# Tail after the expert loop: residual summed with the last block's output in PSUM for two tiles, and the final norm reading PSUM

A Trainium2 kernel in raw Bass, reviewed for correctness before it was run.

## The reference

~~~python
import math
import jax, jax.numpy as jnp
from jax import lax
import numpy as np
D_MODEL = 1024
BATCH = 1
SEQ = 256
DEPTH = 1
DEC_BATCH = 1
DEC_SEQ = 64
PAST_LEN = 512
CHUNK = 64
EPS = 1e-6
D_S5 = 512
S5_GROUP = 16
S5_GROUPS = D_S5 // S5_GROUP
S5_STATE = 64
ML_HEADS = 4
ML_HEAD_DIM = 128
D_ML = ML_HEADS * ML_HEAD_DIM
N_EXPERTS = 32
TOP_K = 4
D_FF = 1024
SWIGLU_LIMIT = 7.0
SWIGLU_ALPHA = 1.702
MOE_BLOCK = 128
D_IN = D_S5 + 4 * D_ML + 2 * ML_HEADS + 2 * D_MODEL
kernel_name = 'hybrid_s5_mlstm_moe_stream_step'
def rmsnorm(x, w):
    xf = x.astype(jnp.float32)
    xf = xf * lax.rsqrt(jnp.mean(xf * xf, axis=-1, keepdims=True) + EPS)
    return (xf * w.astype(jnp.float32)).astype(x.dtype)
def _complex_affine_combine(e1, e2):
    a1r, a1i, b1r, b1i = e1
    a2r, a2i, b2r, b2i = e2
    return (a2r * a1r - a2i * a1i,
            a2r * a1i + a2i * a1r,
            a2r * b1r - a2i * b1i + b2r,
            a2r * b1i + a2i * b1r + b2i)
def s5_scan(u, h0_re, h0_im, a_re, a_im, log_dt, b_re, b_im, c_re, c_im, d_skip):
    f32 = jnp.float32
    bsz, L, _ = u.shape
    uf = u.astype(f32).reshape(bsz, L, S5_GROUPS, S5_GROUP)
    ar = a_re.astype(f32)
    ai = a_im.astype(f32)
    dt = jnp.exp(log_dt.astype(f32))[:, None]
    mag = jnp.exp(dt * ar)
    abar_re = mag * jnp.cos(dt * ai)
    abar_im = mag * jnp.sin(dt * ai)
    den = ar * ar + ai * ai
    fr = ((abar_re - 1.0) * ar + abar_im * ai) / den
    fi = (abar_im * ar - (abar_re - 1.0) * ai) / den
    br = b_re.astype(f32)
    bi = b_im.astype(f32)
    bbar_re = fr[..., None] * br - fi[..., None] * bi
    bbar_im = fr[..., None] * bi + fi[..., None] * br
    bu_re = jnp.einsum('blgc,gpc->blgp', uf, bbar_re)
    bu_im = jnp.einsum('blgc,gpc->blgp', uf, bbar_im)
    a_l_re = jnp.broadcast_to(abar_re, bu_re.shape)
    a_l_im = jnp.broadcast_to(abar_im, bu_im.shape)
    p_re, p_im, s_re, s_im = lax.associative_scan(
        _complex_affine_combine, (a_l_re, a_l_im, bu_re, bu_im), axis=1)
    h0r = h0_re.astype(f32)[:, None]
    h0i = h0_im.astype(f32)[:, None]
    h_re = s_re + p_re * h0r - p_im * h0i
    h_im = s_im + p_re * h0i + p_im * h0r
    y = (jnp.einsum('blgp,gcp->blgc', h_re, c_re.astype(f32))
         - jnp.einsum('blgp,gcp->blgc', h_im, c_im.astype(f32)))
    y = y.reshape(bsz, L, D_S5) + d_skip.astype(f32) * uf.reshape(bsz, L, D_S5)
    return y, h_re[:, -1], h_im[:, -1]
def mlstm_chunk(carry, blk):
    C, n, m = carry
    q, k, v, ig, lf = blk
    L = q.shape[2]
    b = jnp.cumsum(lf, axis=-1)
    causal = jnp.tril(jnp.ones((L, L), dtype=bool))
    dmat = jnp.where(causal, b[..., :, None] - b[..., None, :] + ig[..., None, :], -jnp.inf)
    inter = b + m[..., None]
    m_t = jnp.maximum(inter, jnp.max(dmat, axis=-1))
    w_inter = jnp.exp(inter - m_t)
    s = jnp.einsum('bhtd,bhsd->bhts', q, k) * jnp.exp(dmat - m_t[..., None])
    num = jnp.einsum('bhts,bhsd->bhtd', s, v) + w_inter[..., None] * jnp.einsum('bhvk,bhtk->bhtv', C, q)
    den_dot = jnp.sum(s, axis=-1) + w_inter * jnp.einsum('bhk,bhtk->bht', n, q)
    den = jnp.maximum(jnp.abs(den_dot), jnp.exp(-m_t))
    h = num / den[..., None]
    m_new = m_t[..., -1]
    w_end = jnp.exp(b[..., -1:] - b + ig - m_new[..., None])
    decay = jnp.exp(inter[..., -1] - m_new)
    C_new = decay[..., None, None] * C + jnp.einsum('bhs,bhsv,bhsk->bhvk', w_end, v, k)
    n_new = decay[..., None] * n + jnp.einsum('bhs,bhsk->bhk', w_end, k)
    return (C_new, n_new, m_new), h
def mixer(xn, h0_re, h0_im, C0, n0, m0, w_in, b_ig, b_fg, a_re, a_im, log_dt, b_re, b_im,
          c_re, c_im, d_skip, w_s5_glu, ml_gn, w_ml_out, w_out):
    f32 = jnp.float32
    bsz, L, _ = xn.shape
    splits = np.cumsum([D_S5, D_ML, D_ML, D_ML, D_ML, ML_HEADS, ML_HEADS, D_MODEL]).tolist()
    u, q, k, v, o, ig, fg, g_s5, g_ml = jnp.split(jnp.dot(xn, w_in), splits, axis=-1)
    y, hr, hi = s5_scan(u, h0_re, h0_im, a_re, a_im, log_dt, b_re, b_im, c_re, c_im, d_skip)
    glu = jnp.dot(jax.nn.gelu(y), w_s5_glu.astype(f32))
    y_s5 = glu[..., :D_MODEL] * jax.nn.sigmoid(glu[..., D_MODEL:])
    cl = min(CHUNK, L)
    nc = L // cl
    def to_chunks(t):
        return t.astype(f32).reshape(bsz, nc, cl, ML_HEADS, -1).transpose(1, 0, 3, 2, 4)
    qc = to_chunks(q) * (ML_HEAD_DIM ** -0.5)
    kc = to_chunks(k)
    vc = to_chunks(v)
    igc = to_chunks(ig.astype(f32) + b_ig.astype(f32))[..., 0]
    lfc = to_chunks(jax.nn.log_sigmoid(fg.astype(f32) + b_fg.astype(f32)))[..., 0]
    init = (C0.astype(f32), n0.astype(f32), m0.astype(f32))
    (C, n, m), hc = lax.scan(mlstm_chunk, init, (qc, kc, vc, igc, lfc))
    h = hc.transpose(1, 0, 3, 2, 4).reshape(bsz, L, ML_HEADS, ML_HEAD_DIM)
    hcent = h - jnp.mean(h, axis=-1, keepdims=True)
    hn = hcent * lax.rsqrt(jnp.mean(hcent * hcent, axis=-1, keepdims=True) + EPS)
    hn = hn.reshape(bsz, L, D_ML) * ml_gn.astype(f32)
    y_ml = jnp.dot(jax.nn.sigmoid(o.astype(f32)) * hn, w_ml_out.astype(f32))
    mix = jax.nn.sigmoid(g_s5.astype(f32)) * y_s5 + jax.nn.sigmoid(g_ml.astype(f32)) * y_ml
    out = jnp.dot(mix.astype(xn.dtype), w_out)
    return out, (hr, hi, C, n, m)
def moe(x, w_router, b_router, w_gate_up, b_gate_up, w_down, b_down):
    f32 = jnp.float32
    T = x.shape[0]
    logits = jnp.dot(x, w_router).astype(f32) + b_router.astype(f32)
    top_val, top_idx = lax.top_k(logits, TOP_K)
    gates = jax.nn.softmax(top_val, axis=-1)
    M = T * TOP_K
    flat_e = top_idx.reshape(M)
    order = jnp.argsort(flat_e)
    sorted_e = flat_e[order]
    counts = jnp.bincount(flat_e, length=N_EXPERTS)
    padded = (counts + MOE_BLOCK - 1) // MOE_BLOCK * MOE_BLOCK
    starts = jnp.cumsum(counts) - counts
    pends = jnp.cumsum(padded)
    pstarts = pends - padded
    dest_sorted = pstarts[sorted_e] + jnp.arange(M, dtype=jnp.int32) - starts[sorted_e]
    dest = jnp.zeros((M,), jnp.int32).at[order].set(dest_sorted.astype(jnp.int32))
    n_blocks = -(-(M + N_EXPERTS * (MOE_BLOCK - 1)) // MOE_BLOCK)
    buf = jnp.zeros((n_blocks * MOE_BLOCK, x.shape[1]), x.dtype).at[dest].set(jnp.repeat(x, TOP_K, axis=0))
    block_e = jnp.minimum(
        jnp.searchsorted(pends, jnp.arange(n_blocks, dtype=jnp.int32) * MOE_BLOCK, side='right'),
        N_EXPERTS - 1)
    def expert_block(args):
        xb, e = args
        gu = jnp.dot(xb, w_gate_up[e]) + b_gate_up[e]
        g = jnp.minimum(gu[:, :D_FF], SWIGLU_LIMIT)
        up = jnp.clip(gu[:, D_FF:], -SWIGLU_LIMIT, SWIGLU_LIMIT)
        hdn = (up + 1.0) * (g * jax.nn.sigmoid(SWIGLU_ALPHA * g))
        return jnp.dot(hdn, w_down[e]) + b_down[e]
    out_blocks = lax.map(expert_block, (buf.reshape(n_blocks, MOE_BLOCK, -1), block_e))
    out_rows = out_blocks.reshape(n_blocks * MOE_BLOCK, -1)
    y = jnp.einsum('tkd,tk->td', out_rows[dest].reshape(T, TOP_K, -1).astype(f32), gates)
    return y.astype(x.dtype)
def encoder_step(x, states, params):
    s5_re, s5_im, ml_C, ml_n, ml_m = states
    (norm_mix, w_in, b_ig, b_fg, s5_a_re, s5_a_im, s5_log_dt, s5_b_re, s5_b_im, s5_c_re, s5_c_im,
     s5_d, w_s5_glu, ml_gn, w_ml_out, w_out, norm_moe, w_router, b_router, w_gate_up, b_gate_up,
     w_down, b_down, norm_final) = params
    new_re, new_im, new_C, new_n, new_m = [], [], [], [], []
    for l in range(DEPTH):
        mix, (hr, hi, C, n, m) = mixer(
            rmsnorm(x, norm_mix[l]), s5_re[l], s5_im[l], ml_C[l], ml_n[l], ml_m[l],
            w_in[l], b_ig[l], b_fg[l], s5_a_re[l], s5_a_im[l], s5_log_dt[l], s5_b_re[l], s5_b_im[l],
            s5_c_re[l], s5_c_im[l], s5_d[l], w_s5_glu[l], ml_gn[l], w_ml_out[l], w_out[l])
        x = x + mix
        bsz, L, _ = x.shape
        ff = moe(rmsnorm(x, norm_moe[l]).reshape(bsz * L, D_MODEL), w_router[l], b_router[l],
                 w_gate_up[l], b_gate_up[l], w_down[l], b_down[l])
        x = x + ff.reshape(bsz, L, D_MODEL)
        new_re.append(hr)
        new_im.append(hi)
        new_C.append(C)
        new_n.append(n)
        new_m.append(m)
    y = rmsnorm(x, norm_final)
    return y, (jnp.stack(new_re), jnp.stack(new_im), jnp.stack(new_C), jnp.stack(new_n), jnp.stack(new_m))
def setup_inputs(seed: int = 0) -> dict:
    key = jax.random.key(seed)
    ks = jax.random.split(key, 32)
    f32 = jnp.float32
    def nrm(k, shape, scale):
        return jax.random.normal(k, shape, f32) * scale
    n_idx = jnp.arange(S5_STATE, dtype=f32)
    s5_shape = (DEPTH, S5_GROUPS, S5_STATE)
    return {
        'x_prompt': nrm(ks[0], (BATCH, SEQ, D_MODEL), 1.0),
        'x_sample': nrm(ks[1], (DEC_BATCH, DEC_SEQ, D_MODEL), 1.0),
        'state_s5_re': nrm(ks[2], (DEPTH, DEC_BATCH, S5_GROUPS, S5_STATE), 0.1),
        'state_s5_im': nrm(ks[3], (DEPTH, DEC_BATCH, S5_GROUPS, S5_STATE), 0.1),
        'state_ml_C': nrm(ks[4], (DEPTH, DEC_BATCH, ML_HEADS, ML_HEAD_DIM, ML_HEAD_DIM), 0.1),
        'state_ml_n': nrm(ks[5], (DEPTH, DEC_BATCH, ML_HEADS, ML_HEAD_DIM), 0.1),
        'state_ml_m': jax.random.uniform(ks[6], (DEPTH, DEC_BATCH, ML_HEADS), f32, 0.0, 4.0),
        'norm_mix': 1.0 + nrm(ks[7], (DEPTH, D_MODEL), 0.01),
        'w_in': nrm(ks[8], (DEPTH, D_MODEL, D_IN), D_MODEL ** -0.5),
        'b_ig': nrm(ks[9], (DEPTH, ML_HEADS), 0.1) - 1.0,
        'b_fg': jnp.linspace(3.0, 6.0, ML_HEADS, dtype=f32) + nrm(ks[10], (DEPTH, ML_HEADS), 0.1),
        's5_a_re': -0.5 + nrm(ks[11], s5_shape, 0.01),
        's5_a_im': math.pi * n_idx + nrm(ks[12], s5_shape, 0.01),
        's5_log_dt': jax.random.uniform(ks[13], (DEPTH, S5_GROUPS), f32, math.log(1e-3), math.log(1e-1)),
        's5_b_re': nrm(ks[14], (DEPTH, S5_GROUPS, S5_STATE, S5_GROUP), (2 * S5_GROUP) ** -0.5),
        's5_b_im': nrm(ks[15], (DEPTH, S5_GROUPS, S5_STATE, S5_GROUP), (2 * S5_GROUP) ** -0.5),
        's5_c_re': nrm(ks[16], (DEPTH, S5_GROUPS, S5_GROUP, S5_STATE), (2 * S5_STATE) ** -0.5),
        's5_c_im': nrm(ks[17], (DEPTH, S5_GROUPS, S5_GROUP, S5_STATE), (2 * S5_STATE) ** -0.5),
        's5_d': nrm(ks[18], (DEPTH, D_S5), 1.0),
        'w_s5_glu': nrm(ks[19], (DEPTH, D_S5, 2 * D_MODEL), D_S5 ** -0.5),
        'ml_gn': 1.0 + nrm(ks[20], (DEPTH, D_ML), 0.01),
        'w_ml_out': nrm(ks[21], (DEPTH, D_ML, D_MODEL), D_ML ** -0.5),
        'w_out': nrm(ks[22], (DEPTH, D_MODEL, D_MODEL), D_MODEL ** -0.5),
        'norm_moe': 1.0 + nrm(ks[23], (DEPTH, D_MODEL), 0.01),
        'w_router': nrm(ks[24], (DEPTH, D_MODEL, N_EXPERTS), D_MODEL ** -0.5),
        'b_router': nrm(ks[25], (DEPTH, N_EXPERTS), 0.01),
        'w_gate_up': nrm(ks[26], (DEPTH, N_EXPERTS, D_MODEL, 2 * D_FF), D_MODEL ** -0.5),
        'b_gate_up': nrm(ks[27], (DEPTH, N_EXPERTS, 2 * D_FF), 0.01),
        'w_down': nrm(ks[28], (DEPTH, N_EXPERTS, D_FF, D_MODEL), D_FF ** -0.5),
        'b_down': nrm(ks[29], (DEPTH, N_EXPERTS, D_MODEL), 0.01),
        'norm_final': 1.0 + nrm(ks[30], (D_MODEL,), 0.01),
    }
def reference(x_prompt, x_sample, state_s5_re, state_s5_im, state_ml_C, state_ml_n, state_ml_m,
              norm_mix, w_in, b_ig, b_fg, s5_a_re, s5_a_im, s5_log_dt, s5_b_re, s5_b_im,
              s5_c_re, s5_c_im, s5_d, w_s5_glu, ml_gn, w_ml_out, w_out, norm_moe, w_router,
              b_router, w_gate_up, b_gate_up, w_down, b_down, norm_final):
    params = (norm_mix, w_in, b_ig, b_fg, s5_a_re, s5_a_im, s5_log_dt, s5_b_re, s5_b_im, s5_c_re,
              s5_c_im, s5_d, w_s5_glu, ml_gn, w_ml_out, w_out, norm_moe, w_router, b_router,
              w_gate_up, b_gate_up, w_down, b_down, norm_final)
    bp = x_prompt.shape[0]
    f32 = jnp.float32
    zero_states = (jnp.zeros((DEPTH, bp, S5_GROUPS, S5_STATE), f32),
                   jnp.zeros((DEPTH, bp, S5_GROUPS, S5_STATE), f32),
                   jnp.zeros((DEPTH, bp, ML_HEADS, ML_HEAD_DIM, ML_HEAD_DIM), f32),
                   jnp.zeros((DEPTH, bp, ML_HEADS, ML_HEAD_DIM), f32),
                   jnp.zeros((DEPTH, bp, ML_HEADS), f32))
    y_prompt, (p_re, p_im, p_C, p_n, p_m) = encoder_step(x_prompt, zero_states, params)
    y_sample, (s_re, s_im, s_C, s_n, s_m) = encoder_step(
        x_sample, (state_s5_re, state_s5_im, state_ml_C, state_ml_n, state_ml_m), params)
    return (y_prompt, y_sample, p_re, p_im, p_C, p_n, p_m, s_re, s_im, s_C, s_n, s_m)
_drawn_inputs = setup_inputs
def setup_inputs(seed=0):
    import zlib
    import numpy as np
    out = dict(_drawn_inputs(seed))
    spreads = {}
    factors = {'s5_a_re': 4.318, 'b_gate_up': 8.0, 'b_down': 8.0, 'norm_final': 5.538}
    for name, (base, spread) in spreads.items():
        noise = np.random.default_rng([zlib.crc32(name.encode()), seed]).standard_normal(out[name].shape)
        drawn = base * np.exp(spread * noise) if base else spread * noise
        out[name] = __import__('jax').numpy.asarray(drawn.astype(out[name].dtype))
    for name, factor in factors.items():
        out[name] = (out[name] * factor).astype(out[name].dtype)
    return out
~~~

## The kernel before

This version passed the check below.

Parts that the change does not touch are left out, as marked.

~~~python
from contextlib import ExitStack
import numpy as np
import concourse.bass as bass
from concourse import mybir
P = 128
ALU = mybir.AluOpType
ACT = mybir.ActivationFunctionType
AX_X = mybir.AxisListType.X
F32 = mybir.dt.float32
BF16 = mybir.dt.bfloat16
I32 = mybir.dt.int32
U32 = mybir.dt.uint32
D = 1024
DK = D // P
TP, TS = 256, 64
T = TP + TS
TILES = [(0, 128), (128, 128), (256, 64)]
CH = 64
NC = T // CH
NCP = TP // CH
DS5, S5G, S5C, S5P = 512, 32, 16, 64
NJ = S5G * S5P // P
H, HD = 4, 128
NE, TOPK, FF = 32, 4, 1024
FK = FF // P
SLOT = 64
MAXB = -(-T // SLOT)
EPS = 1e-6
LIMIT, ALPHA = 7.0, 1.702
D_IN = DS5 + 4 * H * HD + 2 * H + 2 * D
GATE0 = DS5 + 4 * H * HD
TWO_PI = 6.283185307179586
# ... lines 33 to 35 left out
PI_IN = 3.1415925
TO_TURNS = 1.0 / TWO_PI
ROUND = 1.5 * 2 ** 23
C_ID, C_TRI, C_ONE, C_SLOT, C_EXP = 0, 128, 256, 384, 512
C_KEEP = 544
C_CAUSAL, C_PAR, C_HEAD, C_SEG = 544, 608, 610, 1122
C_PAIR = C_SEG + T
C_GSUM = C_PAIR + 2 * P
C_ALL = C_GSUM + 36
CHUNK = 2048
WIDE = 2 * CHUNK
RING = 8
GU_CHUNKS, DN_CHUNKS = DK // 2, FK // 4
CHUNKS = GU_CHUNKS + DN_CHUNKS
TURN = 4
HH = 6
# ... lines 52 to 74 left out
def hybrid_stream_step(nc, a, out):
    with ExitStack() as ctx:
        def sb(name, shape, dt=F32):
            return ctx.enter_context(nc.sbuf_tensor(name, shape, dt))
        sems = {}
        def S(name):
            if name not in sems:
                sems[name] = ctx.enter_context(nc.semaphore(name))
            return sems[name]
        class Order:
            def __init__(self, eng, name):
                self.eng, self.sem, self.count = eng, S(name), 0
            def start(self, ins):
                self.count += 1
                ins.then_inc(self.sem, 1)
            def wait(self):
                self.eng.wait_ge(self.sem, self.count)
            def __call__(self, ins):
                self.start(ins)
                self.wait()
        FIRST = CHUNKS * WIDE
        big = sb("big", [P, FIRST + 3 * DK * T + 4 * T])
# ... lines 97 to 109 left out
        psum = ctx.enter_context(nc.psum_tensor("psum", [P, 8, 512], F32))
        PJ = [psum[:, 0], psum[:, 1], psum[:, 4], psum[:, 5]]
        GB, UB, DB, HB, XB, PTB, CB = 0, 1, 2, 3, 4, 5, 6
        XT = (2, 6, 4)
        LAST = (CB, GB, DB)
        ident = cst[:, C_ID:C_ID + P]
        ones = cst[:, C_ONE:C_ONE + P]
        def flat(t):
            n = len(t.shape)
            if n == 2:
# ... lines 120 to 128 left out
        DEC_AT = 64
# ... lines 130 to 143 left out
        WORK = r.at
# ... lines 145 to 148 left out
        WORK_END = r.at
# ... lines 150 to 163 left out
        BGS = 5
        NB = (2 * FF + D) // 4
# ... lines 166 to 203 left out
        PARTS = [(q, i) for i in range(2) for q in range(3)] + [(0, 2), (2, 2)]
# ... lines 205 to 254 left out
        G_IN, G_GLU, G_ML, G_OUT = 0, 18, 22, 24
        T_GLU, T_ML, T_OUT = 36, 52, 60
        T_FOUR = 36
        def bank(j):
            return PJ[j % 2] if j < T_FOUR else PJ[j % 4]
        SETUP_B, SETUP_C, SETUP_STATE = 1, 2, 3
        S5_SLOT = (7, 8, 9, 11, 12, 13, 15, 16, 17, 19, 20, 21, 23, 24, 25, 27)
        CH_SLOT, TURN_SLOT = (30, 31, 32, 33, 34), (31, 32, 33, 34, 35)
# ... lines 263 to 307 left out
        def _(sp):
            for i, (t0, n) in enumerate(TILES):
                sp.dma_start(acc[0:n, i, :], x_rows[i]).then_inc(S(f"x_landed{i}"), 16)
            sp.dma_start(cst[:, :], a["consts"][:, 0:C_KEEP]).then_inc(S("cst_landed"), 16)
            sp.dma_start(vecs[0:8, :], a["norm_mix"][0].rearrange("(k p) -> k p", p=P)).then_inc(S("vecs_landed"), 16)
            sp.dma_start(vecs[8:12, :], a["s5_d"][0].rearrange("(k p) -> k p", p=P)).then_inc(S("vecs_landed"), 16)
            sp.dma_start(vecs[12:16, :], a["ml_gn"][0].rearrange("(k p) -> k p", p=P)).then_inc(S("vecs_landed"), 16)
            for g, dmas in enumerate(groups):
# ... lines 316 to 344 left out
                if g == 23:
# ... lines 346 to 348 left out
                    for i, (t0, n) in enumerate(TILES):
                        sp.dma_start(acc[0:n, i, :], x_rows[i]).then_inc(S("res_landed"), 16)
                    sp.dma_start(nmb, a["norm_moe"][0:1, :].to_broadcast([P, D])).then_inc(S("res_landed"), 16)
                if g == 25:
# ... lines 353 to 363 left out
            sp.wait_ge(S("xm_ready"), 3)
            sp.dma_start(nfb, a["norm_final"].rearrange("(a d) -> a d", a=1).to_broadcast([P, D])).then_inc(S("nfb_landed"), 16)
            sp.wait_ge(S("parts_ready"), 3)
            sp.wait_ge(S("mid_ready"), 4)
# ... lines 368 to 370 left out
            sp.wait_ge(S("cum_ready"), 1)
            def load_expert(turn_, r, peeled=False):
                e = turn_ * TURN + r
                if r != 1 or not peeled:
# ... lines 375 to 387 left out
            for i, (t0, n) in enumerate(TILES):
                sp.wait_ge(S("y_ready"), i + 1)
                sp.dma_start(y_rows[i], acc[0:n, i, :]).then_inc(S("y_stored"), 16)
            sp.wait_ge(S("y_stored"), 48)
        @block.tensor
        def _(pe):
# ... lines 394 to 436 left out
            def gate_sum(_):
                pe.wait_ge(S("gpart_ready"), 1)
                c = C_GSUM - C_KEEP
                pe.matmul(psum[0:36, 5, 0:T], cst2[:, c:c + 36], gpart, start=True, stop=True).then_inc(S("gate_mm"), 1)
            def state_in(_):
                pe.wait_ge(S("c0_landed"), 32)
# ... lines 443 to 676 left out
            def combine(g, i):
                t0, n = TILES[i]
                if i == 0:
                    pe.wait_ge(S("osb_ready"), g + 1)
                    pe.wait_ge(S("pt_ready"), g + 1)
                pe.wait_ge(S("added"), 6 * g + (2 * i + 2))
                pe.sem_inc(S("combine_go"), 1)
                for hf in range(2):
                    s64 = slice(SLOT * hf, SLOT * hf + SLOT)
                    mm = pe.matmul(psum[0:n, CB + hf, :], pt[s64, t0:t0 + n], osb[s64, :], start=True, stop=True)
                mm.then_inc(S("combined"), 1)
            pe.wait_ge(S("sel_ready"), 3)
            pe.wait_ge(S("parts_ready"), 3)
# ... lines 690 to 694 left out
            def expert(turn_, r):
                e = turn_ * TURN + r
                first = pe.value_load(cum[0:1, bass.ds(e, 1)], min_val=0, max_val=NE * MAXB)
                end = pe.value_load(cum[0:1, bass.ds(e + 1, 1)], min_val=1, max_val=NE * MAXB)
                with pe.Fori(first, end) as g:
                    pe.wait_ge(S("gu_read"), 2 * g + 2)
                    pe.wait_ge(S("xe_ready"), g + 1)
                    for c in range(GU_CHUNKS):
                        pe.wait_ge(S(f"w_landed{slot(r, c)}"), 16 * loads(turn_, r, c))
                        for k in range(2):
                            for gu in range(2):
                                for hf in range(2):
                                    base = slot(r, c) * WIDE + k * CHUNK + gu * FF + hf * 512
                                    mm = pe.matmul(psum[SLOT * hf:SLOT * hf + SLOT, GB + gu, :], xeT[:, GU_CHUNKS * k + c, :], big[:, base:base + 512],
                                                   start=(c + k == 0), stop=(c == GU_CHUNKS - 1 and k == 1), skip_group_check=True)
                                if c == GU_CHUNKS - 1 and k == 1 and gu == 0:
                                    mm.then_inc(S("gate_done"), 1)
                            if c == GU_CHUNKS - 1 and k == 0:
                                pe.wait_ge(S("csel_ready"), g + 1)
                                for gu in range(2):
                                    for hf in range(2):
                                        base = gu * FF + hf * 512
                                        pe.matmul(psum[SLOT * hf:SLOT * hf + SLOT, GB + gu, :], csel, bgu3[0:3 * NE, base:base + 512],
                                                  start=False, stop=False, skip_group_check=True)
                        mm.then_inc(S("chunks_used"), 1)
                        if c < 3:
                            combine(g, c)
                    pe.wait_ge(S("pw_ready"), g + 1)
                    for i, (t0, n) in enumerate(TILES):
                        mm = turn(psum[:, PTB, t0:t0 + n], pw[0:n, i, :], n)
                    mm.then_inc(S("pt_done"), 1)
                    gather(g + 1)
                    pe.wait_ge(S("hm_ready"), g + 1)
                    pe.wait_ge(S("lo_ready"), g + 1)
                    for m in range(4):
                        mm = turn(psum[:, (HB, UB)[m // 2], m % 2 * P:(m % 2 + 1) * P], hm[:, :, m], P)
                        if m % 2 == 1:
                            mm.then_inc(S("turned"), 1)
                    for hf in range(2):
                        mm = pe.matmul(psum[SLOT * hf:SLOT * hf + SLOT, DB, :], csel, bd3[:, hf * 512:(hf + 1) * 512],
                                       start=True, stop=False, skip_group_check=True)
                    mm.then_inc(S("csel_used"), 1)
                    for c in range(DN_CHUNKS):
                        k_down = slot(r, GU_CHUNKS + c)
                        pe.wait_ge(S(f"w_landed{k_down}"), 16 * loads(turn_, r, GU_CHUNKS + c))
                        for m in range(4):
                            if c == 0 and m == 0:
                                pe.wait_ge(S("lo_ready"), g + 2)
                            if c == 0 and m == 2:
                                pe.wait_ge(S("hi_copied"), g + 2)
                            for hf in range(2):
                                base = k_down * WIDE + m * D + hf * 512
                                mm = pe.matmul(psum[SLOT * hf:SLOT * hf + SLOT, DB, :], hT[:, m, c, :], big[:, base:base + 512],
                                               start=False, stop=(c == DN_CHUNKS - 1 and m == 3), skip_group_check=True)
                        mm.then_inc(S("chunks_used"), 1)
            with pe.Fori(0, NE // TURN) as turn_:
                for r in range(TURN):
                    expert(turn_, r)
            blocks = pe.value_load(cum[0:1, NE:NE + 1], min_val=1, max_val=NE * MAXB)
            pe.wait_ge(S("osb_ready"), blocks + 1)
            pe.wait_ge(S("pt_ready"), blocks + 1)
            pe.wait_ge(S("added"), 6 * blocks + 2)
            pe.sem_inc(S("combine_go"), 1)
            for i, (t0, n) in enumerate(TILES):
                for hf in range(2):
                    s64 = slice(SLOT * hf, SLOT * hf + SLOT)
                    mm = pe.matmul(psum[0:n, LAST[i] + hf, :], pt[s64, t0:t0 + n], osb[s64, :], start=True, stop=True)
                mm.then_inc(S("combined"), 1)
        @block.scalar
        def _(act):
            do = Order(act, "act_order")
            def deviation(i, n, k):
                act.wait_ge(S("ss"), 3 * k + i + 1)
                nc.scalar.activation(st[0:n, 6 + i:7 + i], st[0:n, i:i + 1], ACT.Sqrt, bias=st[0:n, 13:14], scale=1.0 / D).then_inc(S("rms"), 1)
            nc.scalar.preload_act_table(ACT.Sqrt)
            for i, (t0, n) in enumerate(TILES):
                act.wait_ge(S(f"x_landed{i}"), 16)
                nc.scalar.activation(xn[0:n, i, :], acc[0:n, i, :], ACT.Square, accum_out=st[0:n, i:i + 1]).then_inc(S("ss"), 1)
                if i == 0:
                    act.wait_ge(S("eps_set"), 1)
                deviation(i, n, 0)
            act.wait_ge(S("prm_landed"), 80)
            nc.scalar.activation(prm[:, LDT, 2:4], prm[:, LDT, 0:2], ACT.Exp).then_inc(S("factors"), 1)
            act.wait_ge(S("angles"), 1)
            nc.scalar.activation(prm[:, MAG, :], prm[:, X0, :], ACT.Exp).then_inc(S("factors"), 1)
            act.wait_ge(S("angles"), 2)
            nc.scalar.activation(prm[:, SIN, :], prm[:, RED, :], ACT.Sin).then_inc(S("factors"), 1)
            nc.scalar.activation(prm[:, COS, :], prm[:, X2, :], ACT.Sin).then_inc(S("factors"), 1)
            def evac(j, dst, func=ACT.Copy, scale=1.0):
                act.wait_ge(S("pj_done"), j + 1)
                nc.scalar.activation(dst, bank(j)[:, 0:T], func, scale=scale).then_inc(S(f"pj_free{j % 2}"), 1)
            def publish(j, name):
                act.wait_ge(S("pj_free0"), j // 2 + 1)
                act.wait_ge(S("pj_free1"), (j + 1) // 2)
                act.sem_inc(S(name), 1)
            def gate_part(_):
                act.wait_ge(S("gate_mm"), 1)
                nc.scalar.copy(gpart, psum[:, 5, 0:T]).then_inc(S("gpart_ready"), 1)
            def gate_sum(_):
                act.wait_ge(S("gate_mm"), 2)
                act.wait_ge(S("bcol_landed"), 48)
                do(nc.scalar.activation(rows[R_IG], psum[0:H, 5, 0:T], ACT.Identity, bias=bcol[0:H, 0:1]))
                do(nc.scalar.activation(rows[R_LF], psum[32:32 + H, 5, 0:T], ACT.Identity, bias=bcol[32:32 + H, 0:1]))
                act.sem_inc(S("gate_rows"), 1)
            def softplus(_):
                act.wait_ge(S("fabs"), 1)
                do(nc.scalar.activation(rows[R_A], rows[R_B], ACT.Exp, scale=-1.0))
                nc.scalar.activation(rows[R_AL], rows[R_A], ACT.Ln, bias=1.0).then_inc(S("softplus"), 1)
            def sines(q):
                js = slice(4 * q, 4 * q + 4)
                act.wait_ge(S("turns"), min(q, 1) + 1)
                sine = nc.scalar.activation
# ... lines 807 to 817 left out
            def c_matrix(_):
                act.wait_ge(S("setup_turned"), SETUP_C)
                do(nc.scalar.copy(flat(ctt[:, 0]), psum[:, 6, :]))
                nc.scalar.mul(flat(ctt[:, 1]), psum[:, 7, :], -1.0).then_inc(S("setup_read"), 1)
            def b_matrix(_):
                act.wait_ge(S("setup_turned"), SETUP_B)
                do(nc.scalar.copy(flat(btz[:, 0]), psum[:, 6, :]))
                do(nc.scalar.copy(flat(btz[64:128, 1]), psum[0:64, 7, :]))
                do(nc.scalar.copy(flat(btz[0:64, 1]), psum[64:128, 7, :]))
                act.sem_inc(S("setup_read"), 1)
            def row_factors(_):
# ... lines 829 to 831 left out
            def row_columns(_):
                act.wait_ge(S("cols_mm"), 1)
                do(nc.scalar.copy(wcol[:, 0:2], cut(psum[:, 5, 0:2 * NC * 2], 2, NC, 2)))
                do(nc.scalar.activation(wcol[:, 2], cut(psum[:, 5, 2 * NC * 2:3 * NC * 2], NC, 2), ACT.Exp, scale=-1.0))
                nc.scalar.copy(flat(dec), psum[:, 5, DEC_AT:DEC_AT + H * NC]).then_inc(S("cols_ready"), 1)
            def decay_exp(a_):
                act.wait_ge(S("dm_read"), a_ + 1)
# ... lines 839 to 846 left out
            def states_out(s):
                act.wait_ge(S("co_done"), s + 1)
                nc.scalar.copy(flat(stage[s][0]), psum[:, 6, :]).then_inc(S("co_read"), 1)
                nc.scalar.copy(stage[s][1], psum[0:H, 7, 0:P]).then_inc(S("co_read"), 1)
                act.wait_ge(S("co_read"), 2 * s + 2)
# ... lines 852 to 929 left out
            for q in range(3):
                r32 = slice(q * NE, (q + 1) * NE)
                nc.scalar.copy(sel[r32], ident[r32, r32][:, :, None].to_broadcast([NE, NE, SLOT])).then_inc(S("sel_ready"), 1)
            def middle(i, n):
                act.wait_ge(S("rest"), i + 1)
                nc.scalar.copy(parts[0:n, 1, i, :], xm[i][0:n, :]).then_inc(S("mid_ready"), 1)
                if n < P:
                    nc.scalar.copy(parts[n:P, 0, i, :], xm[i][0:n, :]).then_inc(S("mid_ready"), 1)
            def root_table():
                do(nc.scalar.activation(st[0:1, 12:13], ones[0:1, 0:1], ACT.Sqrt))
            root_table()
            def root(i):
                n = TILES[i][1]
                act.wait_ge(S("x1_ready"), i + 1)
                nc.scalar.activation(rest[0:n, i, :], acc[0:n, i, :], ACT.Square, accum_out=st[0:n, i:i + 1]).then_inc(S("ss"), 1)
                deviation(i, n, 1)
            root(0)
            for i, (t0, n) in enumerate(TILES):
                if i == 1:
                    root(1)
                    root(2)
                act.wait_ge(S("xm_ready"), i + 1)
                nc.scalar.copy(parts[0:n, 0, i, :], xm[i][0:n, :]).then_inc(S("hi_ready"), 1)
                if i > 0:
                    middle(i - 1, P)
            middle(2, TS)
            for i, (t0, n) in enumerate(TILES):
                act.wait_ge(S("top_ready"), i + 1)
                _, t8, _, f8 = top[i]
                nc.scalar.activation(f8[:, 4:8], t8[:, 0:4], ACT.Exp, bias=f8[:, 8:9], accum_out=f8[:, 9:10]).then_inc(S("top_exp"), 1)
            act.wait_ge(S("cum_ready"), 1)
            nc.scalar.preload_act_table(ACT.Sigmoid)
            with act.Fori(0, NE) as e:
                first = act.value_load(cum[0:1, bass.ds(e, 1)], min_val=0, max_val=NE * MAXB)
                end = act.value_load(cum[0:1, bass.ds(e + 1, 1)], min_val=1, max_val=NE * MAXB)
                with act.Fori(first, end) as g:
                    act.wait_ge(S("gu_read"), 2 * g + 3)
                    nc.scalar.activation(sg, gm, ACT.Sigmoid, scale=ALPHA).then_inc(S("sg_ready"), 1)
                    act.wait_ge(S("turned"), 2 * g + 1)
                    nc.scalar.activation(flat(hT[:, 0:2]), psum[:, HB, 0:2 * P], ACT.Copy).then_inc(S("lo_ready"), 1)
                    act.wait_ge(S("chunks_used"), CHUNKS * g + 2 * CHUNKS)
                    act.wait_ge(S("combined"), 3 * g + 3)
                    nc.scalar.activation(osb, psum[:, DB, :], ACT.Copy).then_inc(S("osb_ready"), 1)
            root_table()
            for i, (t0, n) in enumerate(TILES):
                act.wait_ge(S("acc_ready"), i + 1)
                nc.scalar.activation(square2[0:n, i, :], acc[0:n, i, :], ACT.Square, accum_out=st[0:n, i:i + 1]).then_inc(S("ss"), 1)
                deviation(i, n, 2)
            act.wait_ge(S("states_stored"), 160)
        @block.gpsimd
        def _(pool):
            do = Order(pool, "pool_order")
            nc.gpsimd.memset(wg, 0.0).then_inc(S("wg_zero"), 1)
            nc.gpsimd.memset(bpad, 0.0).then_inc(S("bpad_zero"), 1)
            pool.wait_ge(S("cnat_landed"), 32)
            pool.wait_ge(S("cst2_landed"), 16)
            for k in range(2):
                for par in range(2):
                    c = C_PAR - C_KEEP + par
                    do(nc.gpsimd.tensor_scalar(cpad[:, k, :, par, :], cnat[:, k], cst2[:, c:c + 1], None, ALU.mult))
            pool.sem_inc(S("cpad_ready"), 1)
            pool.wait_ge(S("xnT_ready"), 3)
            nc.gpsimd.memset(vn[:, :, :, HD:HD + 1], 1.0).then_inc(S("vn_ones"), 1)
            def s5_in(j):
                b, o = j % 2, j % HH
                C, Sn = ct[:, j, :], sn[:, j, :]
                if j % 4 == 0:
                    pool.wait_ge(S("sines"), 5 * (j // 4 + 1))
                pool.wait_ge(S("g_ready"), j + 1)
                if j >= HH:
                    pool.wait_ge(S("y_done"), (j - HH) // 4 + 1)
                    pool.wait_ge(S("fin_ready"), j - HH + 1)
                tt = nc.gpsimd.tensor_tensor
                do.start(tt(ptmp[:, 0, :], Sn, zz[:, b, 1, :], ALU.mult))
                do.start(tt(hh[:, o, 0, :], C, zz[:, b, 0, :], ALU.mult))
                do.start(tt(ptmp[:, 1, :], Sn, zz[:, b, 0, :], ALU.mult))
                do(tt(hh[:, o, 1, :], C, zz[:, b, 1, :], ALU.mult))
                do(tt(hh[:, o, 0, :], hh[:, o, 0, :], ptmp[:, 0, :], ALU.subtract))
                tt(hh[:, o, 1, :], hh[:, o, 1, :], ptmp[:, 1, :], ALU.add).then_inc(S("h_ready"), 1)
                pool.wait_ge(S("h_ready"), j + 1)
            def chunk(c):
                if c == 0:
                    pool.wait_ge(S("kv_ready"), 2)
                    pool.wait_ge(S("vn_ones"), 1)
                    pool.wait_ge(S("cols_ready"), 1)
                    pool.wait_ge(S("y_done"), 4)
                else:
                    pool.wait_ge(S("u_done"), c)
                nc.gpsimd.tensor_tensor(vw, vn[:, c], wcol[:, 1, c, :][:, :, None].to_broadcast([P, 2, HD + 1]),
# ... lines 1019 to 1029 left out
            pool.sem_inc(S("zeros_set"), 1)
            for name, n in (("cur_set", 1), ("added", 2), ("gu_read", 2), ("lo_ready", 1), ("hi_copied", 1), ("gathered", 1),
                            ("pt_done", 1), ("pool_pw", 3), ("csel_used", 1), ("chunks_used", CHUNKS)):
                pool.sem_inc(S(name), n)
            pool.wait_ge(S("ss"), 6)
            pool.wait_ge(S("group_used"), 28)
            do(nc.gpsimd.memset(pt, 0.0))
            pool.sem_inc(S("osb_ready"), 1)
            pool.sem_inc(S("pt_ready"), 1)
            pool.wait_ge(S("cum_ready"), 1)
            with pool.Fori(0, NE) as e:
# ... lines 1041 to 1045 left out
                with pool.Fori(first, end) as g:
# ... lines 1047 to 1050 left out
                    for i in range(3):
                        ts(pb[:, i, :], cst[:, C_SLOT:C_SLOT + SLOT], cur[:, i:i + 1], None, ALU.is_equal).then_inc(S("pool_p"), 1)
                    pool.wait_ge(S("pool_p"), 3 * g + 3)
                    pool.sem_inc(S("p_ready"), 1)
# ... lines 1055 to 1069 left out
                    pool.sem_inc(S("pw_ready"), 1)
                    ts(cur[:, 0:3], cur[:, 0:3], float(SLOT), None, ALU.subtract).then_inc(S("cur_set"), 1)
            pool.sem_inc(S("p_ready"), 1)
        @block.vector
        def _(dve):
# ... lines 1075 to 1080 left out
            def scaled(i):
                n = TILES[i][1]
                inv = inverse_rms(i, n, 0)
                v.tensor_scalar(xn[0:n, i, :], acc[0:n, i, :], inv, None, ALU.mult).then_inc(S("xn_ready"), 1)
            v.memset(st[:, 13:14], EPS).then_inc(S("eps_set"), 1)
            scaled(0)
            scaled(1)
# ... lines 1088 to 1130 left out
            def s5_columns(_):
                dve.wait_ge(S("prmT"), 1)
                v.tensor_copy(flat(pcol), psum[:, 2, 0:6 * NJ]).then_inc(S("pcol_ready"), 1)
                dve.wait_ge(S("pcol_ready"), 1)
                dve.wait_ge(S("bnat_landed"), 32)
# ... lines 1136 to 1162 left out
            def gate_abs(_):
                dve.wait_ge(S("gate_rows"), 1)
                R = rows
                v.scalar_tensor_tensor(out=R[R_B], in0=R[R_LF], scalar=-1.0, in1=R[R_LF], op0=ALU.mult, op1=ALU.max).then_inc(S("fabs"), 1)
            def gate_scan(_):
                R = rows
# ... lines 1169 to 1186 left out
            def s5_in(j):
# ... lines 1188 to 1197 left out
                v.tensor_tensor(zz[:, b, 1, :], C, bi, ALU.mult).then_inc(S("bu_read"), 1)
                do.wait()
                do.start(v.tensor_tensor(zz[:, b, 0, :], zz[:, b, 0, :], dtmp[:, 0, :], ALU.add))
                dve.wait_ge(S("bu_read"), j + 1)
                do(v.tensor_tensor(zz[:, b, 1, :], zz[:, b, 1, :], dtmp[:, 1, :], ALU.subtract))
                for k in range(2):
# ... lines 1204 to 1206 left out
                    do.start(v.tensor_tensor_scan(zs, mag.to_broadcast([P, TS]), zs, pcol[:, M_H0R + k, j:j + 1], ALU.mult, ALU.add))
                do.wait()
                dve.sem_inc(S("g_ready"), 1)
            def s5_out(t):
# ... lines 1211 to 1214 left out
            def weigh(a_):
                dve.wait_ge(S("sc_done"), a_ + 1)
                dve.wait_ge(S("wt_ready"), a_ + 1)
                v.tensor_tensor(flat(wt[:, a_]), psum[:, 6 + a_, 0:T], flat(wt[:, a_]), ALU.mult).then_inc(S("st_ready"), 1)
            def pairs(ap):
                return ap.rearrange("p (b h) v -> p b h v", b=2)
            def banks(b, n):
                return psum[0:n, b:b + 2, 0:2 * (HD + 1)].rearrange("p b (h v) -> p b h v", h=2)
            def chunk(c):
# ... lines 1224 to 1227 left out
                else:
                    old = cn[:, c % 2] if c < NCP else cn0
                    for h in range(H):
                        do.start(v.scalar_tensor_tensor(out=new[:, h, :], in0=old[:, h, :], scalar=dec[:, h, c:c + 1],
                                                        in1=psum[:, 6 + h // 2, (h % 2) * 129:(h % 2) * 129 + 129],
                                                        op0=ALU.mult, op1=ALU.add))
                    do.wait()
                dve.sem_inc(S("cn_ready"), 1)
                dve.wait_ge(S("a_done"), c + 1)
# ... lines 1237 to 1243 left out
                for hp in range(2):
# ... lines 1245 to 1248 left out
                    else:
                        do.start(v.tensor_tensor(num[r64], num[r64], inner, ALU.add))
                do.wait()
                dve.sem_inc(S("num_read"), 1)
                d2 = den[:, 0:2]
# ... lines 1254 to 1259 left out
                for a_ in range(2):
                    do.start(v.bn_stats(bns[:, a_, :], hn[:, a_, :]))
                do.wait()
                for a_ in range(2):
                    do.start(v.bn_aggr(mv[:, a_, :], bns[:, a_, :]))
                do.wait()
                v.tensor_scalar(d2, mv[:, :, 1], EPS, None, ALU.add).then_inc(S("var_ready"), 1)
                dve.wait_ge(S("std_ready"), c + 1)
                s2 = den[:, 2:4]
                do(v.reciprocal(s2, s2))
                for a_ in range(2):
                    do.start(v.tensor_scalar(hn[:, a_, :], hn[:, a_, :], mv[:, a_, 0:1], s2[:, a_:a_ + 1], ALU.subtract, ALU.mult))
                do.wait()
                dve.sem_inc(S("hn_ready"), 1)
            def turn(c):
                dve.wait_ge(S("hT_done"), c + 1)
                for h in range(H):
                    o = oT[:, h, c * CH:(c + 1) * CH]
                    at = (h % 2) * P + (h // 2) * CH
                    do.start(v.scalar_tensor_tensor(out=o, in0=psum[:, 5, at:at + CH], scalar=vc[:, 12 + h:13 + h],
                                                    in1=o, op0=ALU.mult, op1=ALU.mult))
                do.wait()
                dve.sem_inc(S("hT_read"), 1)
            steps = dict(s5_columns=s5_columns, turns=turns, gate_abs=gate_abs, gate_scan=gate_scan, decay_matrix=decay_matrix,
# ... lines 1284 to 1315 left out
            def turned_rows(i):
                t0, n = TILES[i]
                dve.wait_ge(S("xmT"), i + 1)
                src = cut(flat(psum[:, XT[i]:XT[i] + 2, :]), DK, P)[:, :, 0:n]
                v.tensor_copy(xnT[:, :, t0:t0 + n], src).then_inc(S("xmT_ready"), 1)
            def residual(gg, i):
                n = TILES[i][1]
# ... lines 1323 to 1358 left out
            for group in ((0,), (1, 2)):
                if group == (1, 2):
                    first_rest(2)
                for i in group:
                    n, lg, t8, i8, f8 = of(i)
                    dve.wait_ge(S("logits"), i + 1)
                    do.start(v.tensor_tensor(lg, psum[0:n, i, 0:NE], brt[0:n, :], ALU.add))
                do.wait()
                for i in group:
                    n, lg, t8, i8, f8 = of(i)
                    do.start(v.max(t8, lg))
                do.wait()
                for i in group:
                    n, lg, t8, i8, f8 = of(i)
                    do.start(v.max_index(i8, t8, lg))
                do.wait()
                for i in group:
                    n, lg, t8, i8, f8 = of(i)
                    do.start(v.tensor_copy(f8[:, 0:TOPK], i8[:, 0:TOPK]))
                do.wait()
                for k in range(TOPK):
                    for i in group:
                        n, lg, t8, i8, f8 = of(i)
                        m = msk[0:n, i, :]
                        if k == 0:
                            do.start(v.tensor_scalar(m, exps[0:n, :], f8[:, 0:1], None, ALU.is_equal))
                        else:
                            do.start(v.scalar_tensor_tensor(out=m, in0=exps[0:n, :], scalar=f8[:, k:k + 1], in1=m,
                                                            op0=ALU.is_equal, op1=ALU.add))
                    do.wait()
                dve.sem_inc(S("mask_ready"), len(group))
                for i in group:
# ... lines 1391 to 1397 left out
            cnt = psum[0:1, 3, 0:NE]
            do(v.tensor_scalar(cumf[:, 0, 1:], cnt, float(SLOT), 1.0, ALU.is_gt, ALU.add))
            for b in range(2, MAXB):
                do(v.scalar_tensor_tensor(out=cumf[:, (b - 1) % 2, 1:], in0=cnt, scalar=float(b * SLOT), in1=cumf[:, b % 2, 1:],
                                          op0=ALU.is_gt, op1=ALU.add))
            do(v.tensor_tensor_scan(cumf[:, 2, 1:], ones[0:1, 0:NE], cumf[:, (MAXB - 2) % 2, 1:], 0.0, ALU.mult, ALU.add))
            do(v.tensor_copy(cum[:, :], cumf[:, 2, :]))
            dve.sem_inc(S("cum_ready"), 1)
            last_rest(1)
            last_rest(2)
            for i, (t0, n) in enumerate(TILES):
                n, lg, t8, i8, f8 = of(i)
                dve.wait_ge(S("top_exp"), i + 1)
                do(v.reciprocal(f8[:, 10:11], f8[:, 9:10]))
                do(v.tensor_scalar(f8[:, 11:15], f8[:, 4:8], f8[:, 10:11], None, ALU.mult))
                for k in range(TOPK):
                    dst = tk[0:n, :] if k else lg
                    do(v.tensor_scalar(dst, exps[0:n, :], f8[:, k:k + 1], f8[:, 11 + k:12 + k], ALU.is_equal, ALU.mult))
                    if k:
                        do(v.tensor_tensor(lg if k < TOPK - 1 else tab[0:n, :, 3 + i], lg, tk[0:n, :], ALU.add))
            dve.sem_inc(S("gates_tab"), 1)
            def x_columns(g):
                dve.wait_ge(S("gathered"), g + 2)
                v.tensor_copy(flat(xeT), psum[:, XB, :]).then_inc(S("xe_ready"), 1)
            def add(g, i):
                n = TILES[i][1]
                dve.wait_ge(S("combined"), 3 * g + (i + 1))
                for hf in range(2):
                    x = acc[0:n, i, hf * 512:(hf + 1) * 512]
                    v.tensor_tensor(x, x, psum[0:n, CB + hf, :], ALU.add).then_inc(S("added"), 1)
            x_columns(0)
            with dve.Fori(0, NE) as e:
                first = dve.value_load(cum[0:1, bass.ds(e, 1)], min_val=0, max_val=NE * MAXB)
                end = dve.value_load(cum[0:1, bass.ds(e + 1, 1)], min_val=1, max_val=NE * MAXB)
                with dve.Fori(first, end) as g:
                    for i in range(3):
                        add(g, i)
                    dve.wait_ge(S("gate_done"), g + 1)
                    v.tensor_scalar(gm, psum[:, GB, :], LIMIT, None, ALU.min).then_inc(S("gu_read"), 1)
                    dve.wait_ge(S("chunks_used"), CHUNKS * g + (CHUNKS + GU_CHUNKS))
                    v.tensor_scalar(um, psum[:, UB, :], LIMIT, -LIMIT, ALU.min, ALU.max).then_inc(S("gu_read"), 1)
                    dve.wait_ge(S("sg_ready"), g + 1)
                    v.tensor_tensor(sg, gm, sg, ALU.mult).then_inc(S("swished"), 1)
                    dve.wait_ge(S("swished"), g + 1)
                    dve.wait_ge(S("gu_read"), 2 * g + 4)
                    v.scalar_tensor_tensor(out=flat(hm), in0=um, scalar=1.0, in1=sg, op0=ALU.add, op1=ALU.mult).then_inc(S("hm_ready"), 1)
                    dve.wait_ge(S("pt_done"), g + 2)
                    v.tensor_copy(pt, psum[:, PTB, 0:T]).then_inc(S("pt_ready"), 1)
                    x_columns(g + 1)
                    dve.wait_ge(S("turned"), 2 * g + 2)
                    v.tensor_copy(flat(hT[:, 2:4]), psum[:, UB, 0:2 * P]).then_inc(S("hi_copied"), 1)
            blocks = dve.value_load(cum[0:1, NE:NE + 1], min_val=1, max_val=NE * MAXB)
            dve.wait_ge(S("nfb_landed"), 16)
            def last_adds(i):
                n = TILES[i][1]
                dve.wait_ge(S("combined"), 3 * blocks + (i + 1))
                for hf in range(2):
                    x = acc[0:n, i, hf * 512:(hf + 1) * 512]
                    v.tensor_tensor(x, x, psum[0:n, LAST[i] + hf, :], ALU.add).then_inc(S("added"), 1)
                dve.wait_ge(S("added"), 6 * blocks + (2 * i + 4))
                dve.sem_inc(S("acc_ready"), 1)
            for i in range(3):
                last_adds(i)
            for i, (t0, n) in enumerate(TILES):
                inv = inverse_rms(i, n, 2)
                v.scalar_tensor_tensor(out=acc[0:n, i, :], in0=acc[0:n, i, :], scalar=inv, in1=nfb[0:n, :],
                                       op0=ALU.mult, op1=ALU.mult).then_inc(S("y_ready"), 1)
_INS = ["x_prompt", "x_sample", "state_s5_re", "state_s5_im", "state_ml_C", "state_ml_n", "state_ml_m",
        "norm_mix", "w_in", "b_ig", "b_fg", "s5_a_re", "s5_a_im", "s5_log_dt", "s5_b_re", "s5_b_im",
        "s5_c_re", "s5_c_im", "s5_d", "w_s5_glu", "ml_gn", "w_ml_out", "w_out", "norm_moe", "w_router",
        "b_router", "w_gate_up", "b_gate_up", "w_down", "b_down", "norm_final"]
_STATES = [(1, 1, S5G, S5P), (1, 1, S5G, S5P), (1, 1, H, HD, HD), (1, 1, H, HD), (1, 1, H)]
_OUTS = [(1, TP, D), (1, TS, D)] + _STATES + _STATES
def kernel(**inputs):
    import numpy as _np
    import concourse.bacc as _bacc
    from concourse import mybir as _mybir
    from concourse.bass_utils import run_bass_kernel_spmd as _run
    nc = _bacc.Bacc("TRN2", target_bir_lowering=False, num_devices=1)
    arrays, args = {}, {}
    for name in _INS + ["consts"]:
        x = shape_constants() if name == "consts" else _np.ascontiguousarray(inputs[name])
        arrays[f"in_{name}_dram"] = x
        args[name] = nc.dram_tensor(f"in_{name}_dram", x.shape, _mybir.dt.from_np(x.dtype), kind="ExternalInput").ap()
    outs = [nc.dram_tensor(f"out_{i}_dram", s, F32, kind="ExternalOutput").ap() for i, s in enumerate(_OUTS)]
    hybrid_stream_step(nc, args, outs)
    r = _run(nc, [arrays], core_ids=[0])
    return tuple(r.results[0][f"out_{i}_dram"] for i in range(len(_OUTS)))
~~~

## The change

The tail after the last expert block is shortened. For token tiles 0 and 2, the TensorEngine streams the residual `acc` through an identity matrix into the PSUM banks and then accumulates the last block's weighted output on top, so VectorE no longer adds them. ScalarE's Square and VectorE's final normalisation read those sums straight from PSUM. Tile 1 keeps the VectorE add, which runs in parallel, and tile 0's identity matmuls are issued before the waits on `osb` and `pt`.

~~~diff
--- before.py
+++ after.py
@@ -750,17 +750,30 @@
             with pe.Fori(0, NE // TURN) as turn_:
                 for r in range(TURN):
                     expert(turn_, r)
             blocks = pe.value_load(cum[0:1, NE:NE + 1], min_val=1, max_val=NE * MAXB)
+            pe.wait_ge(S("added"), 6 * blocks + 2)
+            pe.sem_inc(S("combine_go"), 1)
+            def stream(i):
+                t0, n = TILES[i]
+                for hf in range(2):
+                    pe.matmul(psum[0:n, LAST[i] + hf, :], ident[0:n, 0:n], acc[0:n, i, hf * 512:(hf + 1) * 512],
+                              start=True, stop=False, skip_group_check=True)
+            def weighted(i):
+                t0, n = TILES[i]
+                for hf in range(2):
+                    s64 = slice(SLOT * hf, SLOT * hf + SLOT)
+                    mm = pe.matmul(psum[0:n, LAST[i] + hf, :], pt[s64, t0:t0 + n], osb[s64, :], start=(i == 1), stop=True,
+                                   skip_group_check=True)
+                mm.then_inc(S("sums"), 1)
+            stream(0)
             pe.wait_ge(S("osb_ready"), blocks + 1)
             pe.wait_ge(S("pt_ready"), blocks + 1)
-            pe.wait_ge(S("added"), 6 * blocks + 2)
             pe.sem_inc(S("combine_go"), 1)
-            for i, (t0, n) in enumerate(TILES):
-                for hf in range(2):
-                    s64 = slice(SLOT * hf, SLOT * hf + SLOT)
-                    mm = pe.matmul(psum[0:n, LAST[i] + hf, :], pt[s64, t0:t0 + n], osb[s64, :], start=True, stop=True)
-                mm.then_inc(S("combined"), 1)
+            weighted(0)
+            weighted(1)
+            stream(2)
+            weighted(2)
         @block.scalar
         def _(act):
             do = Order(act, "act_order")
             def deviation(i, n, k):
@@ -971,10 +984,15 @@
                     act.wait_ge(S("combined"), 3 * g + 3)
                     nc.scalar.activation(osb, psum[:, DB, :], ACT.Copy).then_inc(S("osb_ready"), 1)
             root_table()
             for i, (t0, n) in enumerate(TILES):
-                act.wait_ge(S("acc_ready"), i + 1)
-                nc.scalar.activation(square2[0:n, i, :], acc[0:n, i, :], ACT.Square, accum_out=st[0:n, i:i + 1]).then_inc(S("ss"), 1)
+                if i == 1:
+                    act.wait_ge(S("acc_ready"), 1)
+                    x = cut(acc[0:n, i, :], 2, 512)
+                else:
+                    act.wait_ge(S("sums"), i + 1)
+                    x = psum[0:n, LAST[i]:LAST[i] + 2, :]
+                nc.scalar.activation(cut(square2[0:n, i, :], 2, 512), x, ACT.Square, accum_out=st[0:n, i:i + 1]).then_inc(S("ss"), 1)
                 deviation(i, n, 2)
             act.wait_ge(S("states_stored"), 160)
         @block.gpsimd
         def _(pool):
@@ -1445,23 +1463,21 @@
                     v.tensor_copy(pt, psum[:, PTB, 0:T]).then_inc(S("pt_ready"), 1)
                     x_columns(g + 1)
                     dve.wait_ge(S("turned"), 2 * g + 2)
                     v.tensor_copy(flat(hT[:, 2:4]), psum[:, UB, 0:2 * P]).then_inc(S("hi_copied"), 1)
-            blocks = dve.value_load(cum[0:1, NE:NE + 1], min_val=1, max_val=NE * MAXB)
             dve.wait_ge(S("nfb_landed"), 16)
-            def last_adds(i):
-                n = TILES[i][1]
-                dve.wait_ge(S("combined"), 3 * blocks + (i + 1))
-                for hf in range(2):
-                    x = acc[0:n, i, hf * 512:(hf + 1) * 512]
-                    v.tensor_tensor(x, x, psum[0:n, LAST[i] + hf, :], ALU.add).then_inc(S("added"), 1)
-                dve.wait_ge(S("added"), 6 * blocks + (2 * i + 4))
-                dve.sem_inc(S("acc_ready"), 1)
-            for i in range(3):
-                last_adds(i)
+            dve.wait_ge(S("sums"), 2)
+            for hf in range(2):
+                x = acc[:, 1, hf * 512:(hf + 1) * 512]
+                do.start(v.tensor_tensor(x, x, psum[:, LAST[1] + hf, :], ALU.add))
+            do.wait()
+            dve.sem_inc(S("acc_ready"), 1)
             for i, (t0, n) in enumerate(TILES):
                 inv = inverse_rms(i, n, 2)
-                v.scalar_tensor_tensor(out=acc[0:n, i, :], in0=acc[0:n, i, :], scalar=inv, in1=nfb[0:n, :],
+                if i != 1:
+                    dve.wait_ge(S("sums"), i + 1)
+                x = acc[0:n, i, :] if i == 1 else flat(psum[0:n, LAST[i]:LAST[i] + 2, :])
+                v.scalar_tensor_tensor(out=acc[0:n, i, :], in0=x, scalar=inv, in1=nfb[0:n, :],
                                        op0=ALU.mult, op1=ALU.mult).then_inc(S("y_ready"), 1)
 _INS = ["x_prompt", "x_sample", "state_s5_re", "state_s5_im", "state_ml_C", "state_ml_n", "state_ml_m",
         "norm_mix", "w_in", "b_ig", "b_fg", "s5_a_re", "s5_a_im", "s5_log_dt", "s5_b_re", "s5_b_im",
         "s5_c_re", "s5_c_im", "s5_d", "w_s5_glu", "ml_gn", "w_ml_out", "w_out", "norm_moe", "w_router",
~~~

## The check

The check is the build for the chip, then a run in the instruction-level simulator with its race detector on. The run must end, and the outputs must be finite and agree with the reference within bounds. The ways it can end:

A. it passes
B. a data race: two accesses to the same memory (SBUF, PSUM or DRAM) that nothing orders, a PSUM bank conflict among them
C. a semaphore race: a wait that different increments can meet, or an increment or clear that is not ordered with a wait and can change what the wait sees
D. deadlock or hang: instructions wait on each other for ever, whether the build finds the cycle, the simulator stops, or the run times out
E. NaN or inf turns up in an output or on the way
F. wrong values: finite, but they differ from the reference by more than the check allows
G. a read of memory that was never written or still holds another tile's data, or an access out of bounds
H. the build refuses the kernel: no space, an operand or instruction that the hardware rules do not allow, or a check of the builder such as low-precision accumulation
I. the chip stops the program with an error

## The review, before the run

**Early `stream(0)`, banks 6 and 7.** It now runs before the `osb_ready` and `pt_ready` waits, behind only `pe.wait_ge(S("added"), 6 * blocks + 2)`.
- Pool seeds `added` with 2 and every block adds 3 tiles × 2 halves = 6. The wait therefore means that every loop add has finished.
- Those adds were the last readers of banks 6 and 7 and the last writers of `acc`, so both the PSUM write and the read of `acc[0]` are ordered.
- ACT may still be copying DB (bank 2) into `osb`, which is a different bank.

**Banks 0 to 3.** `weighted(1)` and `stream(2)` come after `osb_ready >= blocks + 1`.
- That last `osb` copy waited for all `chunks_used`, and those matmuls waited for `lo_ready` and `hi_copied`.
- `hi_copied` is VectorE's last loop instruction, so the readers of GB, UB, DB and HB are all finished.

**Accumulation.** Tiles 0 and 2 use `start=True, stop=False` in `stream`, then `start=(i == 1)`, which is False, in `weighted`.
- Each half has its own bank, and the two matmuls have the same `n` and 512 columns. The PSUM page of the Trainium skill says a matmul without the first flag adds where the written bit is set. `stream` has just set every bit needed.
- Tile 1 uses start=True and is added to `acc` on VectorE. No tile counts the residual twice.
- `ident[0:n, 0:n]` against fp32 `acc` gives the residual back.

**Semaphores.**
- `sums` is incremented by PE alone, in order 1, 2, 3. ACT waits 1 and 3; VectorE waits 2, 1 and 3.
- `combined` now ends at 3·blocks, and ACT's largest visible wait, `3 * g + 3` at g = blocks−1, is exactly that.
- `added` ends at 6·blocks+2, and nothing shown waits for more.
- `acc_ready` gets one increment and one wait of 1.
- `combine_go` gets one extra PE increment, and nothing shown waits for it.
- The name `sums` appears in no visible earlier code.

**Deadlock.** ACT tile 0 needs only PE. VectorE's tile 1 add needs `sums` 2. ACT tile 1 needs `acc_ready`, which VectorE posts before it waits for `rms`. ACT tile 2 needs `sums` 3. There is no cycle.

**Overwriting `acc`.**
- VectorE writes `acc[0]` and `acc[2]` after `sums` 1 and 3, which PE posts after the streams that read them.
- For tile 1, the in-place add closes with `do.wait()`. ACT's read of `acc[1]` precedes `rms`, which `inverse_rms` must consume before the final write.

**Two readers of one bank.** ACT's Square and VectorE's final read share banks 6/7 and 2/3. Square, `ss`, Sqrt, `rms` and `inverse_rms` order them. While ACT reads 6/7, VectorE works on 0/1 and PE on 2/3.

**`square2` and `st`.** ACT no longer gets tile 0 through VectorE, but PE's waits on `osb_ready` and `added` carry the whole VectorE loop forward. Reuse of `square2` and the `st` columns stays ordered.

**Shapes.** `cut(..., 2, 512)` matches `psum[0:n, b:b+2, :]`. Two-bank reads are already used in `turned_rows`. The final `scalar_tensor_tensor` has a single PSUM tensor input.

**Least trust.** Two places remain.
- `accum_out` now follows a `[n, 2, 512]` pattern instead of `[n, 1024]`. The ScalarE tables page says the accumulator adds along the free dimension, so one total per partition is expected. Both patterns are also contiguous.
- For tile 2, `stream` uses rows 0–63 into bank 3, then `weighted` hf=1 uses rows 64–127 into the same bank. A rows 0–63 matmul into bank 2 stands between them, and matmuls start and complete in program order, so overlap is unlikely.

Chances: A 86%, B 4%, C 1%, D 2%, E 1%, F 3%, G 1%, H 2%, I 0%.

Forecast: A

## The result

The version failed with a data race.

~~~text
PsumBankConflict: PSUM bank conflict (core 0): PE WRITE(psum) and the earlier PE WRITE(psum) both use PSUM bank 3, partitions 0-31, and nothing orders them: the earlier instruction is PE instruction #5161 and engine PE is only synchronized with PE instructions through #5153. PSUM collision: two Tensor Engine matmuls from different row tiles (stationary operands at SBUF partitions 0 and 64, tiling mode 64x64) write the same PSUM bank quadrant (partitions 0-63 and 0-63) without ordering. The PE array runs different row tiles of one tiling mode concurrently; on trn2 this is NRT error 1004 (PSUM_COLLISION) at 4 or more fp32 columns per matmul and silently wrong sums at 1-2 columns. Order the two with a semaphore wait, or put them on different banks. (neuron-cc's scheduler fences such pairs, in a pass concourse does not run; Tile serializes the accesses to each PSUM bank.)
Prior Instruction I-2756 :  PE Matmult out=[dt.float32@psum_set+1536:[[4096, 64], [1, 512]]] in=[dt.float32@acc_set+2560:[[3072, 64], [1, 512]], dt.float32@cst_set:[[544, 64], [1, 64]]] start_tensor_calc=True stop_tensor_calc=False tile_size=(64, 64) tile_position=(0, 0) 
Current Instruction I-2758 :  PE Matmult out=[dt.float32@psum_set+1536:[[4096, 64], [1, 512]]] in=[dt.float32@m2_set+788480:[[12288, 64], [1, 512]], dt.float32@m2_set+790752:[[12288, 64], [1, 64]]] start_tensor_calc=False stop_tensor_calc=True tile_size=(64, 64) tile_position=(64, 0)  update:S[sums]++1
~~~

## The repair

A later version passed the same check. Against the failing version:

~~~diff
--- before.py
+++ after.py
@@ -750,19 +750,19 @@
             with pe.Fori(0, NE // TURN) as turn_:
                 for r in range(TURN):
                     expert(turn_, r)
             blocks = pe.value_load(cum[0:1, NE:NE + 1], min_val=1, max_val=NE * MAXB)
             pe.wait_ge(S("added"), 6 * blocks + 2)
             pe.sem_inc(S("combine_go"), 1)
             def stream(i):
                 t0, n = TILES[i]
                 for hf in range(2):
-                    pe.matmul(psum[0:n, LAST[i] + hf, :], ident[0:n, 0:n], acc[0:n, i, hf * 512:(hf + 1) * 512],
+                    pe.matmul(psum[0:n, LAST[i] + hf, :], ident[:, 0:n], acc[:, i, hf * 512:(hf + 1) * 512],
                               start=True, stop=False, skip_group_check=True)
             def weighted(i):
                 t0, n = TILES[i]
                 for hf in range(2):
                     s64 = slice(SLOT * hf, SLOT * hf + SLOT)
                     mm = pe.matmul(psum[0:n, LAST[i] + hf, :], pt[s64, t0:t0 + n], osb[s64, :], start=(i == 1), stop=True,
                                    skip_group_check=True)
                 mm.then_inc(S("sums"), 1)
             stream(0)
@@ -993,18 +993,20 @@
                     x = psum[0:n, LAST[i]:LAST[i] + 2, :]
                 nc.scalar.activation(cut(square2[0:n, i, :], 2, 512), x, ACT.Square, accum_out=st[0:n, i:i + 1]).then_inc(S("ss"), 1)
                 deviation(i, n, 2)
             act.wait_ge(S("states_stored"), 160)
         @block.gpsimd
         def _(pool):
             do = Order(pool, "pool_order")
             nc.gpsimd.memset(wg, 0.0).then_inc(S("wg_zero"), 1)
             nc.gpsimd.memset(bpad, 0.0).then_inc(S("bpad_zero"), 1)
+            pool.wait_ge(S("bpad_zero"), 1)
+            do(nc.gpsimd.memset(acc[TS:P, 2, :], 0.0))
             pool.wait_ge(S("cnat_landed"), 32)
             pool.wait_ge(S("cst2_landed"), 16)
             for k in range(2):
                 for par in range(2):
                     c = C_PAR - C_KEEP + par
                     do(nc.gpsimd.tensor_scalar(cpad[:, k, :, par, :], cnat[:, k], cst2[:, c:c + 1], None, ALU.mult))
             pool.sem_inc(S("cpad_ready"), 1)
             pool.wait_ge(S("xnT_ready"), 3)
             nc.gpsimd.memset(vn[:, :, :, HD:HD + 1], 1.0).then_inc(S("vn_ones"), 1)
~~~

## Which parts matter

Each of these was run through the same check:

- only the part of the repair at lines 759 to 759 (from `pe.matmul(psum[0:n, LAST[i] + hf, :], ident[0:n, 0:n], acc[0:n, i, hf `) of the failing version: read memory that it had not written, or went out of bounds ("RuntimeError: Attempt to read data for sbuf tensor acc (id: 8) accessed memory that's partially uninitialized")
- only the part of the repair at lines 1002 to 1002 (from `pool.wait_ge(S("cnat_landed"), 32)`) of the failing version: failed with a data race, as before

## Why

**The fault.** `TILES[2]` is `(256, 64)` and `LAST[2]` is `DB` = 2, so tile 2 uses banks 2 and 3. Its four matmuls are issued by `stream(2)` and then `weighted(2)`:
- stream, hf 0: `ident[0:n, 0:n]` and `acc[0:n, ...]`, SBUF partitions 0–63, into bank 2.
- stream, hf 1: the same partitions, into bank 3.
- weighted, hf 0: `pt[0:64]` and `osb[0:64]`, into bank 2.
- weighted, hf 1: `pt[64:128]` and `osb[64:128]`, into bank 3.

Every one is a 64-row, 64-column matmul. In bank 2 both writes come from the row tile at partition 0. In bank 3 the first comes from row tile 0 and the second from row tile 64, both in tiling mode 64x64, and both write partitions 0–63. No wait stands between `stream(2)` and `weighted(2)`.

The message names this pair. `psum_set+1536` is 3 × 512, bank 3. `acc_set+2560` is 2 × 1024 + 512, tile 2, half 1. The two tile positions are (0, 0) and (64, 0), and the second instruction carries `S[sums]++1`. By the tool's text the array runs different row tiles of one tiling mode concurrently. Issue order on PE therefore does not order these two writes.

The matmul between them, weighted hf 0, sits in row tile 0 and writes bank 2. The tool does not count it as ordering the pair.

The old tail wrote each of these banks once, with no identity matmul before it. Tile 0 was not reported, although its matmuls come earlier in program order. Its `stream(0)` has n = 128 and spans all the rows, so it is not a 64-row tile beside another.

**The repair.** `ident[:, 0:n]` and `acc[:, i, ...]` make `stream(2)` contract over 128 partitions. The identity matmul now covers both row halves, so it and the weighted matmul at partition 64 are no longer separate row tiles of one mode. This is the form that tile 0 already had. It removes the cause rather than hiding it: the pair of half-height tiles in one bank no longer exists.

The sum is unchanged as long as `acc[64:128, 2]` is finite, because rows 64–127 of `ident[:, 0:64]` are zero. The visible code writes only `acc[0:n, 2, :]`, and the run of the operand change alone stopped on bytes of `acc` that had not been written. `memset(acc[TS:P, 2, :], 0.0)` fills them.

The runs of parts decide the roles. The operand change alone stops on uninitialised `acc`. The Pool part alone leaves the race. So the operand change cures the race, and the memset is what makes that operand change readable; both are needed.

**Not settled.**
- The added `pool.wait_ge(S("bpad_zero"), 1)` was run only together with the memset, so its own need is not shown.
- The message's #5153 is consistent with PE being unordered since before `stream(0)`, but the numbering is not explained.
- A wait between the two matmuls, which the tool also suggests, was not run.

The `sums` semaphore and the ACT and VectorE readers have no part in the fault. The move of the sums into PSUM brought it in through the 64-row operands of `stream(2)`. The later version keeps all of these, with that operand widened, and passes.

## On a chip

Harm is to be reckoned with on a chip, though it is not shown here. The PSUM page of the Trainium skill reports that two TensorEngine writes from different row tiles of one tiling mode into one bank and quadrant raise the collision error, status 1004, at 4 or more fp32 columns, and these matmuls write 512. This kernel itself was not run on a chip in anything shown, nor is it shown whether the matmul between the two, which shares the first one's row tile, would keep them apart in time.

## The review in hindsight

The review found the exact place and then dismissed it. It wrote that `stream` uses rows 0–63 into bank 3 and `weighted` hf=1 "uses rows 64–127 into the same bank". It closed with "a rows 0–63 matmul into bank 2 stands between them, and matmuls start and complete in program order, so overlap is unlikely".

Two things were assumed there. Ordered starts and ends were taken to exclude overlap, but two matmuls on different row tiles can begin and finish in order and still run together. The matmul in between was taken as a separator, yet it occupies the lower row tile, while the later one uses rows 64–127, and the tool does not count it as ordering the pair.

The code was enough to decide it. Both operands have 64 partitions, at offsets 0 and 64. Both outputs are `psum[0:64, 3, :]`. No `wait_ge` lies between `stream(2)` and `weighted(2)`. "Unlikely" is also not the test, because the check asks whether anything orders the two accesses.

The accumulation paragraph checked bank, width and flags but not the partitions of the stationary operands. The checks of semaphore counts and of ACT and VectorE order were not contradicted: the later version keeps that structure and passes.

## What to carry to other kernels

When matmuls into one PSUM bank contract over fewer than 128 partitions, write down the start partition of each stationary operand next to its output bank. Do not leave two different row tiles of one tiling mode on the same bank and quadrant to PE program order: look for a wait or an explicit drain that shows the first matmul complete, or for a layout that removes the pair, as the full-height operand did here. When an operand is widened to full height, check that the added rows have been written, since a zero weight does not excuse an uninitialised read.
